# A change to a kernel

A Trainium2 kernel in Tile. Each change is traced through the code before it is run; then its result is given, and at the end why.

## The inputs

From the reference program:

~~~python
D_MODEL = 1024
BATCH = 1
SEQ = 1024
DEPTH = 1
NSA_HEADS = 8
NSA_KV_GROUPS = 2
NSA_HPG = NSA_HEADS // NSA_KV_GROUPS
NSA_HEAD_DIM = 64
NSA_WIDTH = NSA_HEADS * NSA_HEAD_DIM
NSA_KV_WIDTH = NSA_KV_GROUPS * NSA_HEAD_DIM
CMP_BLOCK = 32
CMP_STRIDE = 16
CMP_HIDDEN = 128
SLC_BLOCK = 64
SLC_TOPK = 16
WINDOW = 512
N_BRANCH = 3
FORCED_SCORE = 1.0e4
MLA_HEADS = 8
MLA_NOPE_DIM = 64
MLA_ROPE_DIM = 32
MLA_V_DIM = 64
MLA_WIDTH = MLA_HEADS * MLA_V_DIM
MLA_Q_RANK = 256
MLA_KV_RANK = 128
MIX_WIDTH = NSA_WIDTH + MLA_WIDTH
Q_BLOCK = 128
ROPE_THETA = 10000.0
NORM_EPS = 1e-6
NEG_INF = -1e30
IN_SIZES = (
    NSA_WIDTH,
    NSA_KV_WIDTH, NSA_KV_WIDTH,
    NSA_KV_WIDTH, NSA_KV_WIDTH,
    NSA_KV_WIDTH, NSA_KV_WIDTH,
    NSA_HEADS * N_BRANCH,
    NSA_WIDTH,
    MLA_Q_RANK,
    MLA_KV_RANK,
    MLA_ROPE_DIM,
    MLA_WIDTH,
)
IN_WIDTH = sum(IN_SIZES)
IN_OFFSETS = tuple(int(o) for o in np.cumsum(IN_SIZES)[:-1])
kernel_name = "hymba_nsa_mla_adaln_block"
def setup_inputs(seed: int = 0) -> dict:
    key = jax.random.key(seed)
    ks = jax.random.split(key, 20)
    f32 = jnp.float32
    L, D = DEPTH, D_MODEL
    def nrm(k, shape, fan_in, gain=1.0):
        return jax.random.normal(k, shape, f32) * (gain * fan_in ** -0.5)
    def gain(k, shape):
        return 1.0 + 0.02 * jax.random.normal(k, shape, f32)
    x = jax.random.normal(ks[0], (BATCH, SEQ, D), f32)
    c = jax.random.normal(ks[1], (BATCH, D), f32)
    offset = jax.random.randint(ks[2], (BATCH, 1), 0, 1024, dtype=jnp.int32)
    positions = offset + jnp.arange(SEQ, dtype=jnp.int32)[None, :]
    return {
        "x": x,
        "c": c,
        "positions": positions,
        "ada_w": nrm(ks[3], (L, D, 3 * D), D, 0.5),
        "ada_b": 0.01 * jax.random.normal(ks[4], (L, 3 * D), f32),
        "norm_g": gain(ks[5], (L, D)),
        "w_in": nrm(ks[6], (L, D, IN_WIDTH), D),
        "cmp_pos": 0.02 * jax.random.normal(ks[7], (L, CMP_BLOCK, NSA_HEAD_DIM), f32),
        "cmp_k_w1": nrm(ks[8], (L, CMP_BLOCK * NSA_HEAD_DIM, CMP_HIDDEN), CMP_BLOCK * NSA_HEAD_DIM),
        "cmp_k_w2": nrm(ks[9], (L, CMP_HIDDEN, NSA_HEAD_DIM), CMP_HIDDEN),
        "cmp_v_w1": nrm(ks[10], (L, CMP_BLOCK * NSA_HEAD_DIM, CMP_HIDDEN), CMP_BLOCK * NSA_HEAD_DIM),
        "cmp_v_w2": nrm(ks[11], (L, CMP_HIDDEN, NSA_HEAD_DIM), CMP_HIDDEN),
        "q_norm_g": gain(ks[12], (L, MLA_Q_RANK)),
        "w_q_up": nrm(ks[13], (L, MLA_Q_RANK, MLA_HEADS * (MLA_NOPE_DIM + MLA_ROPE_DIM)), MLA_Q_RANK),
        "kv_norm_g": gain(ks[14], (L, MLA_KV_RANK)),
        "w_kv_up": nrm(ks[15], (L, MLA_KV_RANK, MLA_HEADS * (MLA_NOPE_DIM + MLA_V_DIM)), MLA_KV_RANK),
        "w_out": nrm(ks[16], (L, MIX_WIDTH, D), MIX_WIDTH),
        "final_norm_g": gain(ks[17], (D,)),
    }
def setup_inputs(seed=0):
    import zlib
    import numpy as np
    out = dict(_drawn_inputs(seed))
    spreads = {}
    factors = {'ada_b': 8.0,
     'norm_g': 8.0,
     'cmp_pos': 8.0,
     'cmp_k_w1': 7.643,
     'cmp_k_w2': 7.547,
     'cmp_v_w1': 2.91,
     'q_norm_g': 8.0,
     'w_q_up': 3.309,
     'kv_norm_g': 8.0,
     'final_norm_g': 2.874}
    for name, (base, spread) in spreads.items():
        noise = np.random.default_rng([zlib.crc32(name.encode()), seed]).standard_normal(out[name].shape)
        drawn = base * np.exp(spread * noise) if base else spread * noise
        out[name] = __import__('jax').numpy.asarray(drawn.astype(out[name].dtype))
    for name, factor in factors.items():
        out[name] = (out[name] * factor).astype(out[name].dtype)
    return out
~~~

## The kernel

This version passes the check below. Parts that the changes do not touch are left out, as marked.

~~~python
import math
from contextlib import ExitStack
import numpy as np
import concourse.bass as bass
import concourse.tile as tile
from concourse import bass_isa, mybir
from concourse.masks import make_identity
from concourse._compat import with_exitstack
F32 = mybir.dt.float32
F32R = mybir.dt.float32r
F16 = mybir.dt.float16
BF16 = mybir.dt.bfloat16
I32 = mybir.dt.int32
AF = mybir.ActivationFunctionType
ALU = mybir.AluOpType
AX = mybir.AxisListType
PSUM = bass.MemoryType.PSUM
DRAM = bass.MemoryType.DRAM
P = 128
D = 1024
S = 1024
NT = S // P
KD = D // P
H = 8
G = 2
DH = 64
WIN_T = 512 // P
NCMP = 63
CPAD = 96
L_MIN = 2.0 ** -14
CSTR = 16
CBLK = 32
ROPE = 32
QR = 256
EPS = 1e-6
NEG = -1e30
FAR = -1e38
TINY = 1e-30
MAGIC = 12582912.0
TWO_PI = 2.0 * math.pi
# ... lines 41 to 43 left out
PI_LO = float(np.nextafter(np.float32(math.pi), np.float32(0)))
HALF_PI = float(np.float32(math.pi / 2))
NINV = 48
SC_NSA = DH ** -0.5
SC_MLA = 96.0 ** -0.5
FILLS = 36
DELAY = 3
GSTEP = 3
LAG = 3
SIDE = 16
NSETS = 4
MLA_LAG = 3
MLA_HB = 4
MLA_EB = 2
MLA_AHEAD = 2
MLA_WO = 27
WRING = 12
HB = 4
EB = 3
NSA_P = 0.0
MLAG = 1
ENGS = ("PE",)
NSA_L = 0.0
NSA_H = 0.3
MLA_L = 0.25
P_LOG = 11.0 * math.log(2.0)
V_TOP = 8192.0
O_Q, O_KC, O_KS, O_KW, O_ZN, O_CQ, O_CKV, O_ZM = 0, 512, 768, 1024, 1304, 1816, 2072, 2232
def f32(ap):
    return ap.bitcast(F32)
def rope_freqs():
    out = []
    for half in (DH // 2, ROPE // 2):
        e = -np.arange(half, dtype=np.float32) / np.float32(half)
        out.append((10000.0 ** e.astype(np.float64)).astype(np.float32))
    return np.concatenate(out)
@with_exitstack
def hybrid_block(ctx, tc, x, c, positions, ada_w, ada_b, norm_g, w_in, cmp_pos, cmp_k_w1, cmp_k_w2,
# ... lines 82 to 88 left out
    def pool(stack, name, side="left"):
        return stack.enter_context(tc.tile_pool(name=name, bufs=1, side=side, reuse_waits="tile"))
    keep = pool(ctx, "keep")
    ps_o = ctx.enter_context(tc.tile_pool(name="ps_o", bufs=1, space=PSUM))
    ps_stack = ExitStack()
    ps = [ps_stack.enter_context(tc.tile_pool(name="ps_a", bufs=1, space=PSUM, reuse_waits="tile"))]
    def next_psum(name):
        ps_stack.close()
        ps[0] = ps_stack.enter_context(tc.tile_pool(name=name, bufs=1, space=PSUM, reuse_waits="tile"))
    dram = ctx.enter_context(tc.tile_pool(name="dram", bufs=1, space=DRAM))
    def bank(tag, name, bufs):
        return ps[0].tile([P, 512], F32, tag=tag, name=name, bufs=bufs)
    def mm_bank(name):
        return bank("mm", name, 3)
    def mx_bank(name):
        return bank("mx", name, 3)
    def o_bank(name, i):
        return ps_o.tile([P, 512], F32, tag=f"o{i}", name=name, bufs=1)
    ident = keep.tile([P, P], F32, name="ident")
    make_identity(nc, ident)
    ones_pp = keep.tile([P, P], F32, name="ones_pp")
    nc.vector.memset(ones_pp, 1.0)
    mhalf = keep.tile([P, NT], F32, name="mhalf")
    nc.gpsimd.memset(mhalf, -0.5)
    cols = keep.tile([P, 64], F32, name="cols")
    ab = keep.tile([P, 2, KD], F32, name="ab")
    sc = keep.tile([P, KD], F32, name="sc")
    rcos = keep.tile([P, NT, ROPE], F32, name="rcos")
    rsin = keep.tile([P, NT, ROPE], F32, name="rsin")
    tcc = keep.tile([64, 64], F32, name="tcc")
    tsc = keep.tile([64, 64], F32, name="tsc")
    gate_bc = keep.tile([P, D], F32, name="gate_bc")
    sel = keep.tile([64, 3], F32, name="sel")
    vinv = keep.tile([P, 4], F32, name="vinv")
    vsc = keep.tile([P, 4], F32, name="vsc")
    z_dram = dram.tile([S, D], F32, name="z_dram")
    def rstd_of(dst, ss, n, width):
        v = keep.tile([P, width], F32, name="rv", tag=f"rv{width}", bufs=2)
        nc.vector.tensor_scalar(v, ss, 1.0 / n, EPS, op0=ALU.mult, op1=ALU.add)
        nc.gpsimd.tensor_tensor(dst, v, mhalf[:, :width], op=ALU.pow)
    def rope_to(dst, src, cos, sin, nh, half, pl, rows=P, eng=None, tw=256):
        w = 2 * half
        t1 = pl.tile([P, tw], F32, name="rt1", tag="rt1", bufs=2)[:, :nh * w].rearrange("p (h d) -> p h d", h=nh)
        t2 = pl.tile([P, tw], F32, name="rt2", tag="rt2", bufs=2)[:, :nh * w].rearrange("p (h d) -> p h d", h=nh)
        nc.vector.tensor_tensor(t1[:rows], src, cos[:, None, :].to_broadcast([rows, nh, w]), op=ALU.mult)
        nc.vector.tensor_tensor(t2[:rows, :, :half], src[:, :, half:],
                                sin[:, None, :half].to_broadcast([rows, nh, half]), op=ALU.mult)
        nc.vector.tensor_tensor(t2[:rows, :, half:], src[:, :, :half],
                                sin[:, None, half:].to_broadcast([rows, nh, half]), op=ALU.mult)
        (eng or nc.gpsimd).tensor_tensor(dst, t1[:rows], t2[:rows], op=ALU.add)
    def top_scale(i, mx):
        g = keep.tile([P, 1], F32, name="vmax", tag="vmax", bufs=2)
        nc.gpsimd.partition_all_reduce(g, mx, channels=P, reduce_op=bass_isa.ReduceOp.max)
        nc.vector.tensor_scalar(vinv[:, i:i + 1], g, TINY, 1.0 / V_TOP, op0=ALU.max, op1=ALU.mult)
        nc.vector.reciprocal(vsc[:, i:i + 1], vinv[:, i:i + 1])
    def split_v(dst, src, i):
        nc.scalar.activation(dst[..., :DH], src, AF.Copy, scale=vsc[:, i:i + 1])
        nc.vector.scalar_tensor_tensor(dst[..., DH + 1:], src, vsc[:, i:i + 1], dst[..., :DH],
                                       op0=ALU.mult, op1=ALU.subtract)
    w_r = w_in.rearrange("(k p) n -> p k n", p=P)
    WMAX = 288
    proj = ExitStack()
    hpool = pool(proj, "hpool", "right")
    hh = [hpool.tile([P, S], F32R, name=f"hh{k}") for k in range(KD)]
    hl = [hpool.tile([P, S], F32R, name=f"hl{k}") for k in range(KD)]
    wpool = pool(proj, "wpool", "right")
    def load_w(pl, c0, width, k2, tag, wmax, bufs, split):
        raw = pl.tile([P, 2, wmax], F32, name="wraw" + tag, tag="wraw" + tag, bufs=2)
        nc.sync.dma_start(raw[:, :, :width], w_r[:, 2 * k2:2 * k2 + 2, c0:c0 + width])
        pairs = []
        for j in range(2):
            whi = pl.tile([P, wmax], F32R, name="whi" + tag, tag="whi" + tag, bufs=bufs)
            wlo = pl.tile([P, wmax], F32R, name="wlo" + tag, tag="wlo" + tag, bufs=bufs)
            nc.scalar.activation(whi[:, :width], raw[:, j, :width], AF.Copy)
            split.tensor_tensor(wlo[:, :width], raw[:, j, :width], f32(whi[:, :width]), op=ALU.subtract)
            pairs.append((whi, wlo))
        return pairs
    early = ExitStack()
    tbl = pool(early, "tbl", "right")
    tcos = tbl.tile([P, NT, DH], F32, name="tcos")
    tsin = tbl.tile([P, NT, DH], F32, name="tsin")
    start = ExitStack()
    sp = pool(start, "sp")
    rows = sp.tile([64, P], F32, name="rows")
# ... lines 173 to 178 left out
    pos_i = sp.tile([8, P], I32, name="pos_i")
    nc.scalar.dma_start(pos_i, positions.rearrange("o (k p) -> (o k) p", p=P))
    posc_i = sp.tile([64, 1], I32, name="posc_i")
# ... lines 182 to 184 left out
    inv = sp.tile([P, NINV], F32, name="inv")
    nc.scalar.dma_start(inv, bass.AP(tensor=freqs.tensor, offset=freqs.offset, ap=[[0, P], [1, NINV]]))
    xnT = sp.tile([P, KD, S], F32, name="xnT")
    ssx = sp.tile([P, NT], F32, name="ssx")
    rsx = sp.tile([P, NT], F32, name="rsx")
# ... lines 190 to 193 left out
    for t in range(NT):
        xi = sp.tile([P, D], F32, name=f"x{t}", tag="x", bufs=4)
        nc.sync.dma_start(xi, x[t * P:(t + 1) * P, :])
        sq = sp.tile([P, D], BF16, name="sq", tag="sq", bufs=1)
# ... lines 198 to 212 left out
    sums = sp.tile([P, KD], F32, name="sums")
# ... lines 214 to 217 left out
    for k in range(KD):
        ad = sp.tile([P, KD, 2, P], F32, name="ad", tag="ad", bufs=2)
# ... lines 220 to 224 left out
        acc = sp.tile([P, 2, P], F32, name="acc", tag="acc", bufs=2)
# ... lines 226 to 235 left out
        hf32 = sp.tile([P, S], F32, name="hf32", tag="hf32", bufs=2)
# ... lines 237 to 251 left out
    pos_f = sp.tile([8, P], F32, name="pos_f")
# ... lines 253 to 255 left out
    posT = sp.tile([P, NT], F32, name="posT")
    nc.vector.tensor_copy(posT, pp[:, :8])
    posc = sp.tile([64, 1], F32, name="posc")
    nc.vector.tensor_copy(posc, posc_i)
    def trig(ang, k1):
        nc.vector.tensor_scalar(k1, ang, 1.0 / TWO_PI, MAGIC, op0=ALU.mult, op1=ALU.add)
        nc.vector.tensor_scalar(k1, k1, -MAGIC, None, op0=ALU.add)
        for cc in (C1, C2, C3):
            nc.vector.scalar_tensor_tensor(ang, k1, -cc, ang, op0=ALU.mult, op1=ALU.add)
        nc.vector.tensor_scalar(ang, ang, PI_LO, -PI_LO, op0=ALU.min, op1=ALU.max)
        nc.vector.scalar_tensor_tensor(k1, ang, -1.0, ang, op0=ALU.mult, op1=ALU.max)
        nc.vector.tensor_scalar(k1, k1, -1.0, HALF_PI, op0=ALU.mult, op1=ALU.add)
    ang = sp.tile([P, NT, NINV], F32, name="ang")
    cang = sp.tile([P, NT, NINV], F32, name="cang")
# ... lines 270 to 272 left out
    for lo, half, tc_, ts_ in ((0, 32, tcos, tsin), (32, 16, rcos, rsin)):
# ... lines 274 to 277 left out
    angc = sp.tile([64, 32], F32, name="angc")
    cangc = sp.tile([64, 32], F32, name="cangc")
# ... lines 280 to 287 left out
    lat = keepm.tile([P, NT, QR + P + ROPE], F32, name="lat")
# ... lines 289 to 291 left out
    ss_mla = keepm.tile([P, 2, NT], F32, name="ss_mla")
    nsa_s = ExitStack()
    keepn = pool(nsa_s, "keepn")
    qall = keepn.tile([P, G * NT, 512], F32R, name="qall")
    qc = [qall[:, (u % G) * NT + u // G] for u in range(NT * G)]
    ka = keepn.tile([P, 2, G, S], F32R, name="ka")
    hl24 = keepn.tile([P, NT * G, 24], F32R, name="hl24")
    v16 = keepn.tile([P, NT, 2, G, 2 * DH + 1], F16, name="v16")
    gl_sb = keepn.tile([P, NT, 24], F32, name="gl_sb")
    kac = keepn.tile([P, G, P], F32R, name="kac")
    kbc = keepn.tile([P, G, P], F32R, name="kbc")
    vc16 = keepn.tile([P, G, 2 * DH + 1], F16, name="vc16")
# ... lines 304 to 307 left out
        for hf in range(2):
# ... lines 309 to 318 left out
    def kv_evac(br):
        def f(t, pt):
            src = pt[:, 0:P].rearrange("p (g d) -> p g d", g=G)
            kt = pe.tile([P, G, DH], F32, name="kt", tag="kt", bufs=5)
            rope_to(kt, src, tcos[:, t], tsin[:, t], G, DH // 2, pe)
            kts[t] = kt
            nc.scalar.activation(v_sb[br][:, t], pt[:, P:2 * P].rearrange("p (g d) -> p g d", g=G), AF.Copy)
            if br == 1:
                nc.scalar.activation(gl_sb[:, t], pt[:, 2 * P:2 * P + 24], AF.Copy)
            if t % 4 == 3:
                pk = mx_bank(f"kT{br}_{t}")
                for i in range(4):
                    nc.tensor.transpose(pk[:, i * P:(i + 1) * P], kts.pop(t - 3 + i).rearrange("p g d -> p (g d)"), ident)
                ks = slice((t - 3) * P, (t + 1) * P)
                for g in range(G):
                    sv = pk[g * 64:(g + 1) * 64]
                    nc.scalar.activation(ka[:64, br, g, ks], sv, AF.Copy)
                    nc.vector.tensor_tensor(ka[64:, br, g, ks], sv, f32(ka[:64, br, g, ks]), op=ALU.subtract)
        return f
    def fill():
        pass
# ... lines 340 to 359 left out
    for br in range(2):
        mx = pe.tile([P, 1], F32, name="vmx", tag="vmx", bufs=2)
# ... lines 362 to 367 left out
    cpr = pe.tile([16, P], F32, name="cpr")
# ... lines 369 to 376 left out
    kcr = pe.tile([64, G, DH], F32, name="kcr")
    nc.vector.memset(kcr, 0.0)
    vcr = pe.tile([P, G, DH], F32, name="vcr")
    nc.vector.memset(vcr, 0.0)
    def compress(ci, w1, w2):
        w1r = w1[0].rearrange("(i p) n -> p i n", p=P)
        w2s = pe.tile([P, DH], F32, name="w2s", tag="w2s", bufs=2)
        nc.scalar.dma_start(w2s, w2[0])
        ph = mx_bank(f"hid{ci}")
        for i4 in range(4):
            w1s = pe.tile([P, 4, P], F32, name="w1s", tag="w1s", bufs=2)
# ... lines 388 to 393 left out
        hb = pe.tile([P, 1], F32, name="hb", tag="hb", bufs=2)
        nc.vector.tensor_copy(hb, ph[:, 128:129])
        hid = pe.tile([P, P], F32, name="hid", tag="hid", bufs=2)
# ... lines 397 to 400 left out
        src = pk[:NCMP, :G * DH].rearrange("n (g d) -> n g d", g=G)
# ... lines 402 to 412 left out
        else:
            nc.vector.tensor_copy(vcr[:NCMP], src)
            mx = pe.tile([P, 1], F32, name="vmx", tag="vmx", bufs=2)
# ... lines 416 to 421 left out
    def q_evac(g):
        def f(t, pt):
            src = pt[:, :256].rearrange("p (h d) -> p h d", h=4)
            qt = pe.tile([P, 4, DH], F32, name="qt", tag="qt", bufs=3)
            rope_to(qt, src, tcos[:, t], tsin[:, t], 4, DH // 2, pe)
            pq = mx_bank(f"qT{g}_{t}")
            for i in range(2):
                nc.tensor.transpose(pq[:, i * P:(i + 1) * P], qt[:, 2 * i:2 * i + 2].rearrange("p h d -> p (h d)"), ident)
            qv = qc[t * G + g].rearrange("p (i e n) -> p i e n", i=2, e=2)
            for e in range(2):
                sv = pq[e * 64:(e + 1) * 64, :256].rearrange("p (i n) -> p i n", i=2)
                nc.scalar.activation(qv[:64, :, e], sv, AF.Copy)
                nc.vector.tensor_tensor(qv[64:, :, e], sv, f32(qv[:64, :, e]), op=ALU.subtract)
        return f
    spans = ((0, 512, "zn"), (512, 768, "cq"), (768, 896, "ckv"), (896, 928, "kr"), (928, 1440, "zm"))
    def late_evac(c0):
        def f(t, pt):
            for lo, hi, kind in spans:
                a, b = max(lo, c0), min(hi, c0 + 288)
                if a >= b:
                    continue
                src, o, w = pt[:, a - c0:b - c0], a - lo, b - a
                if kind[0] == "z":
                    zt = pw.tile([P, 288], F32, name="zt", tag="zt", bufs=2)
                    nc.scalar.activation(zt[:, :w], src, AF.Silu)
                    dst = o + (512 if kind == "zm" else 0)
                    nc.scalar.dma_start(z_dram[t * P:(t + 1) * P, dst:dst + w], zt[:, :w])
                elif kind == "kr":
                    rope_to(kr_sb[:, t:t + 1], src.rearrange("p (o d) -> p o d", o=1), rcos[:, t], rsin[:, t],
                            1, ROPE // 2, pw, tw=32)
                else:
                    sq = pw.tile([P, 192], BF16, name="sqm", tag="sqm", bufs=2)
                    i = (2 if kind == "ckv" else 0) + (1 if o else 0)
                    nc.scalar.activation((cq_sb if kind == "cq" else ckv_sb)[:, t, o:o + w], src, AF.Copy)
                    nc.scalar.activation(sq[:, :w], src, AF.Square, accum_out=ssq[:, i, t:t + 1])
        return f
    def gate_steps():
        for hq in range(4):
            hs = slice(hq * 256, (hq + 1) * 256)
            gacc = pe.tile([P, 256], F32, name="gacc", tag="gacc", bufs=1)
            for kk in range(KD):
                gw = pe.tile([P, 256], F32, name="gw", tag="gw", bufs=3)
# ... lines 464 to 469 left out
            gb = pe.tile([P, 256], F32, name="gb", tag="gw", bufs=3)
# ... lines 471 to 476 left out
    def fill():
        steps[0] += 1
        if steps[0] % GSTEP == 0:
            next(gates_left, None)
# ... lines 481 to 484 left out
    for _ in gates_left:
# ... lines 486 to 488 left out
    kb = kbp.tile([P, 2, G, S], F32R, name="kb")
    for br in range(2):
# ... lines 491 to 493 left out
    ssq = pw.tile([P, 4, NT], F32, name="ssq")
    pm_s = ExitStack()
    pm = pool(pm_s, "pm", "right")
    def causal_mask(pl):
        m = pl.tile([P, 512], F32, name="causal")
        nc.gpsimd.memset(m, 0.0)
        nc.gpsimd.affine_select(m[:, 384:], m[:, 384:], pattern=[[-1, P]], compare_op=ALU.is_ge, fill=NEG,
                                base=0, channel_multiplier=1)
        return m
    causal = causal_mask(pm)
    edge = pm.tile([P, 256], F32, name="edge")
# ... lines 505 to 507 left out
    cmask = pm.tile([P, NT, 64], F32, name="cmask")
# ... lines 509 to 511 left out
    def max_piece(pl, dst, lhs, rhs, w, mask, name, new_bank=mx_bank):
        pm = new_bank(name)
        nc.tensor.matmul(pm[:, :w], lhs, rhs, start=True, stop=True)
        if mask is None:
            nc.vector.tensor_reduce(dst, pm[:, :w], axis=AX.X, op=ALU.max)
        else:
            junk = pl.tile([P, 512], BF16, name="junk", tag="junk", bufs=1)
            nc.vector.tensor_tensor_reduce(out=junk[:, :w], in0=pm[:, :w], in1=mask, scale=1.0, scalar=2.0 * NEG,
                                           op0=ALU.add, op1=ALU.max, accum_out=dst)
    def causal_pieces(q_end):
        if q_end <= 512:
            return [(0, q_end)]
        if q_end == 640:
            return [(0, 384), (384, 640)]
        return [(0, 512), (512, q_end)]
    def neg_split(pl, dst, mp, n, shift):
        nm = pl.tile([P, n], F32, name="nm", tag="nm", bufs=2)
        nc.vector.tensor_reduce(nm, mp, axis=AX.X, op=ALU.max, negate=True)
        nc.vector.tensor_scalar(dst[:, :n], nm, shift, None, op0=ALU.add)
        nc.vector.scalar_tensor_tensor(dst[:, n:], nm, shift, f32(dst[:, :n]), op0=ALU.add, op1=ALU.subtract)
    def drain(gen):
        for _ in gen:
            pass
    def maxes(u):
        t, g = divmod(u, G)
        mp = pm.tile([P, 3, 4, 2], F32, name="mp", tag="mp", bufs=2)
# ... lines 538 to 555 left out
    def all_maxes():
        for g in range(G):
            for t in range(NT):
                yield from maxes(t * G + g)
# ... lines 560 to 564 left out
    def prep(u, pl, bufs, pn):
        qa = pl.tile([P, 512], F32R, name=f"qa{u}", tag="qa", bufs=bufs)
        nc.sync.dma_start(f32(qa[:64]), f32(qc[u][:64]))
        nc.sync.dma_start(f32(qa[64:]), f32(qc[u][:64]))
        nc.tensor.transpose(pn[:24, :P], f32(hl24[:, u]), ident)
        mr = pl.tile([24, P], F32, name="mr", tag="mr", bufs=2)
        nc.vector.tensor_copy(mr, pn[:24, :P])
        for h in range(4):
            nc.sync.dma_start(f32(qc[u][:6, h * P:(h + 1) * P]), mr[h:24:4])
        staged[u] = qa
    def early_prep():
        pm_s.close()
        bm = pool(nsa_s, "bm")
        identr = bm.tile([P, P], F32R, name="identr")
        nc.vector.tensor_copy(identr, ident)
        dmr = bm.tile([P, P], F32R, name="dmr")
        cmr = bm.tile([P, NT, P], F32R, name="cmr")
        for t in range(-1, NT):
            mk = bm.tile([P, P], F32, name="mk", tag="mk", bufs=1)
            nc.gpsimd.memset(mk, 0.0)
            if t < 0:
                nc.gpsimd.affine_select(mk, mk, pattern=[[1, P]], compare_op=ALU.is_ge, fill=FAR, base=0, channel_multiplier=-1)
                nc.vector.tensor_copy(dmr, mk)
            else:
                nc.gpsimd.affine_select(mk, mk, pattern=[[1, P]], compare_op=ALU.is_ge, fill=FAR,
                                        base=t * P - (CBLK - 1), channel_multiplier=-CSTR)
                nc.gpsimd.memset(mk[CPAD:CPAD + 1], 0.0)
                nc.vector.tensor_copy(cmr[:, t], mk)
        for u in range(2):
            prep(u, bm, 2, mx_bank(f"nmT{u}"))
        pre.extend((identr, dmr, cmr))
    def fill():
        share[1] += share[0]
        while share[1] > 0.0:
            w = next(pieces, None)
            if w is None:
                if not pre:
                    early_prep()
                return
            share[1] -= w
# ... lines 605 to 607 left out
    for i in range(2):
        nc.vector.tensor_tensor(ss_mla[:, i], ssq[:, 2 * i], ssq[:, 2 * i + 1], op=ALU.add)
    drain(pieces)
    if not pre:
        early_prep()
    identr, dmr, cmr = pre
    proj.close()
    mixn = [None] * NT
    mixm = [None] * NT
# ... lines 617 to 619 left out
    def every(frac):
        return int((count[0] + 1) * frac + 0.5) > int(count[0] * frac + 0.5)
    def pv(po, c0, ph, pl, n, qs, v, start, stop):
        for j, (a, lo, hi) in enumerate(((ph, 0, 65), (ph, 65, 129), (pl, 0, 65))):
            nc.tensor.matmul(po[:, c0:c0 + hi - lo], a[:n, qs], v[:, lo:hi], start=start and j == 0, stop=stop and j == 2,
                             skip_group_check=True)
    npool = pool(nsa_s, "npool")
    emask = npool.tile([P, P], F32, name="emask")
    nc.gpsimd.memset(emask, 0.0)
    nc.gpsimd.affine_select(emask, emask, pattern=[[-1, P]], compare_op=ALU.is_gt, fill=FAR, base=0, channel_multiplier=1)
    emr = npool.tile([P, P], F32R, name="emr")
    nc.vector.tensor_copy(emr, emask)
    gates = npool.tile([P, NT, 24], F32, name="gates")
    nc.scalar.activation(gates, gl_sb, AF.Exp, scale=-1.0)
    nc.vector.tensor_scalar(gates, gates, 1.0, None, op0=ALU.add)
    nc.vector.reciprocal(gates, gates)
    gv = npool.tile([P, 3, NT, 8], F32, name="gv")
    for br in range(3):
        nc.vector.tensor_scalar(gv[:, br], gates.rearrange("p t (h b) -> p b t h", b=3)[:, (br + 1) % 3], vinv[:, br:br + 1],
                                None, op0=ALU.mult)
    accs, outs = {}, {}
    def merge(u, br):
        t, g = divmod(u, G)
        ov = outs.pop(br)[:, :260].rearrange("p (h d) -> p h d", h=4)
        cf = npool.tile([P, 4], F32, name="cf", tag="cf", bufs=4)
        nc.vector.reciprocal(cf, ov[:, :, DH])
        nc.vector.tensor_tensor(cf, cf, gv[:, br, t, g * 4:(g + 1) * 4], op=ALU.mult)
        o, cfb = ov[:, :, :DH], cf[:, :, None].to_broadcast([P, 4, DH])
        if u not in accs:
            accs[u] = npool.tile([P, 4, DH], F32, name="acc", tag="acc", bufs=2)
            nc.vector.tensor_tensor(accs[u], o, cfb, op=ALU.mult)
            return
        acc = accs[u]
        tmp = npool.tile([P, 4, DH], F32, name="tmp", tag="tmp", bufs=2)
        nc.vector.tensor_tensor(tmp, o, cfb, op=ALU.mult)
        nc.gpsimd.tensor_tensor(acc, acc, tmp, op=ALU.add)
        if br == 0:
            mv = mixn[t][:, g * 256:(g + 1) * 256].rearrange("p (h d) -> p h d", h=4)
            nc.gpsimd.tensor_tensor(mv, mv, acc, op=ALU.mult)
            if g == G - 1:
                nc.sync.dma_start(z_dram[t * P:(t + 1) * P, :512], mixn[t])
# ... lines 661 to 667 left out
    def scores(i):
        pS = ps[0].tile([P, 1024], F32, tag="s", name=f"s{i}", bufs=3)
        for n, (u, br, j, _, _) in enumerate(pairs[i]):
# ... lines 671 to 681 left out
    def exps(i, pS):
        Et = npool.tile([P, 1024], F32, name=f"E{i}", tag="E", bufs=EB)
        ph = npool.tile([P, 1024], F16, name=f"H{i}", tag="H", bufs=HB)
        nc.scalar.activation(Et, pS, AF.Exp, scale=SC_NSA)
        count[0] += 1
        on_dve = every(NSA_H)
        if not on_dve:
            nc.scalar.activation(ph, pS, AF.Exp, scale=SC_NSA)
        return Et, ph, on_dve
    def lows(i, Et, ph, on_dve):
        pl = npool.tile([P, 1024], F16, name=f"L{i}", tag="L", bufs=HB)
        if on_dve:
            nc.vector.tensor_copy(ph, Et)
        nc.gpsimd.tensor_tensor(pl[:, :512], Et[:, :512], ph[:, :512], op=ALU.subtract)
        nc.vector.tensor_tensor(pl[:, 512:], Et[:, 512:], ph[:, 512:], op=ALU.subtract)
        return ph, pl
    def weigh(i, ph, pl):
        done = []
        for n, (u, br, j, first, last) in enumerate(pairs[i]):
            g = u % G
            if first:
                outs[br] = o_bank(f"o{u}_{br}", 1 if br == 1 else 0)
            v = vc16[:, g] if br == 2 else v16[:, j, br, g]
            for h in range(4):
                pv(outs[br], h * 65, ph, pl, P, slice(n * 512 + h * P, n * 512 + (h + 1) * P), v, first and h == 0, last)
            if last:
                done.append((u, br))
        return done
    next_psum("ps_b")
    todo = list(range(2, NT * G))
    def prep_next(u):
        if todo and todo[0] <= u and 1 not in outs:
            prep(todo[0], npool, 4, o_bank(f"nmT{todo[0]}", 1))
            todo.pop(0)
    def load_mixed(t):
        mixn[t] = npool.tile([P, 512], F32, name=f"mixn{t}", tag="mixn", bufs=2)
        nc.sync.dma_start(mixn[t], z_dram[t * P:(t + 1) * P, :512])
    for u in (2, 3):
        prep_next(u)
    load_mixed(0)
    mr = ExitStack()
    rpool = pool(mr, "rpool", "right")
    kvh = rpool.tile([P, S], F32R, name="kvh")
    kvl = rpool.tile([P, S], F32R, name="kvl")
    cqh = [rpool.tile([P, S], F32R, name=f"cqh{k}") for k in range(2)]
    cql = [rpool.tile([P, S], F32R, name=f"cql{k}") for k in range(2)]
    wkh, wkl, wvh, wvl = [rpool.tile([P, H, 64], F32R, name=nm) for nm in ("wkh", "wkl", "wvh", "wvl")]
    wnh, wnl = [rpool.tile([P, 2, H, 64], F32R, name=nm) for nm in ("wnh", "wnl")]
    wrh, wrl = [rpool.tile([P, 2, 2, H, 32], F32R, name=nm) for nm in ("wrh", "wrl")]
    rs = rpool.tile([P, 2, NT], F32, name="rs")
    def split_w(hi, lo, src):
        nc.scalar.activation(hi, src, AF.Copy)
        nc.vector.tensor_tensor(lo, src, f32(hi), op=ALU.subtract)
    def kv_weights():
        raw = npool.tile([P, 1024], F32, name="wkvr", tag="E", bufs=EB).rearrange("p (h n) -> p h n", h=H)
        nc.sync.dma_start(raw, w_kv_up[0].rearrange("p (h n) -> p h n", h=H))
        split_w(wkh, wkl, raw[:, :, :64])
        split_w(wvh, wvl, raw[:, :, 64:])
        vb = npool.tile([P, 2], F32, name="vb")
        nc.vector.tensor_reduce(vb[:, 0:1], raw[:, :, 64:], axis=AX.XY, op=ALU.max, apply_absolute_value=True)
        nc.vector.tensor_scalar(vb[:, 1:2], cols[:, 42:43], vb[:, 0:1], None, op0=ALU.mult)
        nc.vector.scalar_tensor_tensor(vb[:, 0:1], vb[:, 1:2], -1.0, vb[:, 1:2], op0=ALU.mult, op1=ALU.max)
        nc.vector.tensor_scalar(vb[:, 0:1], vb[:, 0:1], 1.01 * P, None, op0=ALU.mult)
        top_scale(3, vb[:, 0:1])
    def q_weights(k):
        raw = npool.tile([P, 1024], F32, name=f"wqr{k}", tag="E", bufs=EB)[:, :768].rearrange("p (h n) -> p h n", h=H)
        nc.sync.dma_start(raw, w_q_up[0, k * P:(k + 1) * P].rearrange("p (h n) -> p h n", h=H))
        split_w(wnh[:, k], wnl[:, k], raw[:, :, :64])
        split_w(wrh[:, k, 0], wrl[:, k, 0], raw[:, :, 64:])
        for j in range(2):
            split_w(wrh[:, k, 1, :, j * 16:(j + 1) * 16], wrl[:, k, 1, :, j * 16:(j + 1) * 16],
                    raw[:, :, 80 - j * 16:96 - j * 16])
    def lat_rstd():
        rstd_of(rs[:, 0], ss_mla[:, 0], QR, NT)
        rstd_of(rs[:, 1], ss_mla[:, 1], P, NT)
    def lat_scale(t):
        nc.vector.tensor_scalar(ckv_sb[:, t], ckv_sb[:, t], rs[:, 1, t:t + 1], None, op0=ALU.mult)
        nc.vector.tensor_scalar(cq_sb[:, t], cq_sb[:, t], rs[:, 0, t:t + 1], None, op0=ALU.mult)
    def lat_turn(i, hf):
        dst_h, dst_l, src, gc = ((kvh, kvl, lambda t: ckv_sb[:, t], 42),
                                 (cqh[0], cql[0], lambda t: cq_sb[:, t, :P], 40),
                                 (cqh[1], cql[1], lambda t: cq_sb[:, t, P:], 41))[i]
        pt = o_bank(f"latT{i}_{hf}", 1)
        for j in range(4):
            nc.tensor.transpose(pt[:, j * P:(j + 1) * P], src(hf * 4 + j), ident)
        hs = slice(hf * 512, (hf + 1) * 512)
        nc.scalar.activation(dst_h[:, hs], pt, AF.Copy, scale=cols[:, gc:gc + 1])
        nc.vector.scalar_tensor_tensor(dst_l[:, hs], pt, cols[:, gc:gc + 1], f32(dst_h[:, hs]),
                                       op0=ALU.mult, op1=ALU.subtract)
    side = [lat_rstd, kv_weights, lambda: q_weights(0), lambda: q_weights(1)]
    side += [lambda t=t: lat_scale(t) for t in range(NT)]
    side += [lambda i=i, hf=hf: lat_turn(i, hf) for i in range(3) for hf in range(2)]
    n_pairs = len(pairs)
    loaded = set()
    s_of, e_of, p_of, m_of = {}, {}, {}, {}
    MANUAL = {mybir.EngineType[e] for e in ENGS}
    with tc.manual_schedule(engines=MANUAL):
        for i in range(n_pairs + LAG + 2):
            if i < n_pairs:
                s_of[i] = scores(i)
                e_of[i] = exps(i, s_of.pop(i))
            if 0 <= i - 1 < n_pairs:
                p_of[i - 1] = lows(i - 1, *e_of.pop(i - 1))
            for u, br in m_of.pop(i - MLAG, ()):
                merge(u, br)
            if 0 <= i - LAG < n_pairs:
                m_of[i] = weigh(i - LAG, *p_of.pop(i - LAG))
            if i < n_pairs:
                u = pairs[i][-1][0]
                before = len(todo)
                prep_next(u + 3)
                if i >= SIDE and len(todo) == before and 1 not in outs and side:
                    side.pop(0)()
                if u % G == 0 and u // G + 1 < NT and u // G not in loaded:
                    loaded.add(u // G)
                    load_mixed(u // G + 1)
# ... lines 798 to 800 left out
    next_psum("ps_c")
    m2pool = pool(ctx, "m2pool")
    mla = ExitStack()
    lpool = pool(mla, "lpool")
    for t in range(NT):
        mixm[t] = m2pool.tile([P, 512], F32, name=f"mixm{t}")
        nc.sync.dma_start(mixm[t], z_dram[t * P:(t + 1) * P, 512:])
    vm16 = lpool.tile([P, NT, H, 129], F16, name="vm16")
    qrs = lpool.tile([P, 2, S], F32R, name="qrs")
    khs, kls, qhs, qls = [], [], [], []
    def add_set(pl):
        i = len(khs)
        for tiles, nm, lo in ((khs, "kh", 64), (kls, "kl", 64), (qhs, "qh", 96), (qls, "ql", 96)):
            tiles.append(pl.tile([P, S], F32R, name=f"{nm}{i}"))
            if i:
                nc.sync.dma_start(f32(tiles[i][lo:]), f32(tiles[0][lo:]))
    add_set(lpool)
    identr = lpool.tile([P, P], F32R, name="identrm")
    nc.vector.tensor_copy(identr, ident)
    dmr = lpool.tile([P, P], F32R, name="dmrm")
    dmk = lpool.tile([P, P], F32, name="dmk")
# ... lines 822 to 824 left out
    def slot(name):
        return ps[0].tile([P, 1024], F32, tag="s", name=name, bufs=3)
    def put_rows(hi, lo, dst, src):
        nc.scalar.activation(hi[dst], src, AF.Copy)
        nc.vector.tensor_tensor(lo[dst], src, f32(hi[dst]), op=ALU.subtract)
# ... lines 830 to 833 left out
    def k_rot():
        pt = slot("krT")
        for t in range(NT):
            nc.tensor.transpose(pt[:32, t * P:(t + 1) * P], kr_sb[:, t], ident)
        put_rows(khs[0], kls[0], slice(64, 96), pt[:32])
    def kq_up(p, kind):
        pt = slot(f"kq{p}_{kind}")
        if kind == 0:
            wh, wl = [w[:, 2 * p:2 * p + 2].rearrange("p h d -> p (h d)") for w in (wkh, wkl)]
            todo = [(wh, kvh), (wh, kvl), (wl, kvh)]
        else:
            todo = []
            for k in range(2):
                wh, wl = [w[:, k, 2 * p:2 * p + 2].rearrange("p h d -> p (h d)") for w in (wnh, wnl)]
                todo += [(wh, cqh[k]), (wh, cql[k]), (wl, cqh[k])]
        for n, (a, b) in enumerate(todo):
            for hf in range(2):
                hs = slice(hf * 512, (hf + 1) * 512)
                nc.tensor.matmul(pt[:, hs], a, b[:, hs], start=(n == 0), stop=(n == len(todo) - 1))
        for i in range(2):
            z = (2 * p + i) % NSETS
            hi, lo = (khs[z], kls[z]) if kind == 0 else (qhs[z], qls[z])
            put_rows(hi, lo, slice(0, 64), pt[i * 64:(i + 1) * 64])
    def q_rot_rows(p):
        for i in range(2 * p % 4, 2 * p % 4 + 2):
            z = i % NSETS
            nc.sync.dma_start(f32(qhs[z][64:96]), f32(qrs[i * 32:(i + 1) * 32, 0]))
            nc.sync.dma_start(f32(qls[z][64:96]), f32(qrs[i * 32:(i + 1) * 32, 1]))
    tabs = []
    def q_tab(nm, tab):
        pt = slot("T" + nm)
        wide = upool.tile([P, NT, 4, ROPE], F32, name="wide", tag="wide", bufs=2)
        if tabs:
            nc.scalar.activation(wide, tab[:, :, None, :].to_broadcast([P, NT, 4, ROPE]), AF.Copy)
        else:
            nc.vector.tensor_copy(wide, tab[:, :, None, :].to_broadcast([P, NT, 4, ROPE]))
        for t in range(NT):
            nc.tensor.transpose(pt[:, t * P:(t + 1) * P], wide[:, t].rearrange("p h d -> p (h d)"), ident)
        turned = upool.tile([P, S], F32, name=nm)
        nc.scalar.activation(turned, pt, AF.Copy)
        tabs.append(turned)
    def q_rot(grp, hf):
        hs = slice(hf * 512, (hf + 1) * 512)
        pt = slot(f"qr{grp}_{hf}")
        for o in range(2):
            n = 0
            for k in range(2):
                wh, wl = [w[:, k, o, grp * 4:grp * 4 + 4].rearrange("p h d -> p (h d)") for w in (wrh, wrl)]
                for a, b in ((wh, cqh[k]), (wh, cql[k]), (wl, cqh[k])):
                    nc.tensor.matmul(pt[:, o * 512:(o + 1) * 512], a, b[:, hs], start=(n == 0), stop=(n == 5))
                    n += 1
        t1 = upool.tile([P, 512], F32, name="qt1", tag="qt1", bufs=2)
        t2 = upool.tile([P, 512], F32, name="qt2", tag="qt2", bufs=2)
        nc.vector.tensor_tensor(t1, pt[:, :512], tabs[0][:, hs], op=ALU.mult)
        nc.vector.tensor_tensor(t2, pt[:, 512:], tabs[1][:, hs], op=ALU.mult)
        nc.gpsimd.tensor_tensor(t1, t1, t2, op=ALU.add)
        nc.scalar.activation(qrs[:, 0, hs], t1, AF.Copy)
        nc.vector.tensor_tensor(qrs[:, 1, hs], t1, f32(qrs[:, 0, hs]), op=ALU.subtract)
    def v_up(t2):
        pt = slot(f"vu{t2}")
        for j in range(2):
            t = 2 * t2 + j
            ts = slice(t * P, (t + 1) * P)
            for n, (a, b) in enumerate(((kvh, wvh), (kvh, wvl), (kvl, wvh))):
                nc.tensor.matmul(pt[:, j * 512:(j + 1) * 512], a[:, ts], b.rearrange("p h d -> p (h d)"),
                                 start=(n == 0), stop=(n == 2))
        split_v(vm16[:, 2 * t2:2 * t2 + 2], pt.rearrange("p (t h d) -> p t h d", t=2, h=H), 3)
    peaks = {}
    def max_m(h, ts):
        kh, qh = khs[h % NSETS], qhs[h % NSETS]
        if h not in peaks:
            peaks[h] = lpool.tile([P, NT], F32, name=f"peak{h}", tag="peak", bufs=2)
        pt = slot(f"mm{h}_{ts[0]}")
# ... lines 907 to 911 left out
        for t, off in zip(ts, offs):
            w = (t + 1) * P
            junk = lpool.tile([P, 1024], BF16, name="junk", tag="junk", bufs=1)
            nc.vector.tensor_tensor_reduce(out=junk[:, :w], in0=pt[:, off:off + w], in1=causal[:, 1024 - w:], scale=1.0,
                                           scalar=2.0 * NEG, op0=ALU.add, op1=ALU.max, accum_out=peaks[h][:, t:t + 1])
    def max_rows(h):
        hl2 = lpool.tile([P, 2 * NT], F32R, name="hl2", tag="hl2", bufs=2)
# ... lines 919 to 921 left out
        nm = lpool.tile([P, NT], F32, name="nm", tag="nm", bufs=2)
# ... lines 923 to 926 left out
        mrow = lpool.tile([2 * NT, P], F32, name="mrow", tag="mrow", bufs=2)
# ... lines 928 to 933 left out
        for hf in range(2):
            todo = [(j, max(0, j - 4 * hf) * P) for j in range(4 * hf + 4)]
            tasks += [(h, hf, todo[i:i + 2]) for i in range(0, len(todo), 2)]
    def scores_m(i):
        h, hf, blks = tasks[i]
# ... lines 939 to 956 left out
        ph = hpool2.tile([P, 1024], F16, name=f"mH{i}", tag="H", bufs=MLA_HB)
        pl = hpool2.tile([P, 1024], F16, name=f"mL{i}", tag="L", bufs=MLA_HB)
# ... lines 959 to 961 left out
        if cut:
            nc.gpsimd.tensor_tensor(pl[:, :cut], Et[:, :cut], ph[:, :cut], op=ALU.subtract)
        if cut < off:
            nc.vector.tensor_tensor(pl[:, cut:off], Et[:, cut:off], ph[:, cut:off], op=ALU.subtract)
        return spans, ph, pl
    po_of = {}
    def merge_m(h, hf):
        ov = po_of.pop(hf)[:, :260].rearrange("p (t d) -> p t d", t=4)
        cf = lpool.tile([P, 4], F32, name="mcf", tag="mcf", bufs=4)
        nc.vector.reciprocal(cf, ov[:, :, 64])
        nc.vector.tensor_scalar(cf, cf, vinv[:, 3:4], None, op0=ALU.mult)
        for i in range(4):
            mv = mixm[hf * 4 + i][:, h * 64:(h + 1) * 64]
            nc.vector.scalar_tensor_tensor(mv, ov[:, i, :64], cf[:, i:i + 1], mv, op0=ALU.mult, op1=ALU.mult)
    def weigh_m(i, spans, ph, pl):
        h, hf, _ = tasks[i]
        for j, c0, off, n in spans:
            if j == 0:
                po_of[hf] = o_bank(f"mo{h}_{hf}", hf)
            for q in range(n // P):
                tq = c0 // P + q
                pv(po_of[hf], tq * 65, ph, pl, P, slice(off + q * P, off + (q + 1) * P), vm16[:, j, h],
                   j == 0 and q == 0, j == 4 * hf + 3)
        if spans[-1][0] == 4 * hf + 3:
            merge_m(h, hf)
    woh = [[None] * KD, [None] * KD]
    wol = [[None] * KD, [None] * KD]
    def load_wo(pl, hf):
        for k in range(KD):
            woh[hf][k] = pl.tile([P, 512], F32R, name=f"woh{hf}_{k}")
            wol[hf][k] = pl.tile([P, 512], F32R, name=f"wol{hf}_{k}")
            wr = pl.tile([P, 512], F32, name="wor", tag="wor", bufs=2)
            nc.sync.dma_start(wr, w_out[k * P:(k + 1) * P, hf * 512:(hf + 1) * 512])
            nc.scalar.activation(woh[hf][k], wr, AF.Copy)
            (nc.vector if k % 2 else nc.gpsimd).tensor_tensor(wol[hf][k], wr, f32(woh[hf][k]), op=ALU.subtract)
            yield
    turns = [(7,), (6, 0), (5, 1), (4, 2), (3,)]
    leads = []
    def peak_leads(h):
        return [(lambda ts=ts: max_m(h, ts)) for ts in turns]
# ... lines 1002 to 1005 left out
    hpool2 = None
# ... lines 1007 to 1030 left out
        hpool2 = pool(mla, "hpool2")
# ... lines 1032 to 1041 left out
        for _ in range(MLA_AHEAD):
# ... lines 1043 to 1071 left out
    gf = op.tile([P, D], F32, name="gf")
    nc.sync.dma_start(gf, bass.AP(tensor=final_norm_g.tensor, offset=final_norm_g.offset, ap=[[0, P], [1, D]]))
    ssy = op.tile([P, NT], F32, name="ssy")
    rsy = op.tile([P, NT], F32, name="rsy")
    mT, ys = {}, {}
    def out_half(t, hf):
        if hf == 0:
            mh = op.tile([P, D], F32R, name="mh", tag="mh", bufs=4)
            ml = op.tile([P, D], F32R, name="ml", tag="ml", bufs=4)
            mixn[t] = op.tile([P, 512], F32, name=f"mixo{t}", tag="mixo", bufs=3)
            nc.sync.dma_start(mixn[t], z_dram[t * P:(t + 1) * P, :512])
            for q4 in range(2):
                pt = mx_bank(f"mT{t}_{q4}")
                for i in range(4):
                    k = q4 * 4 + i
                    nc.tensor.transpose(pt[:, i * P:(i + 1) * P], (mixn, mixm)[k // 4][t][:, k % 4 * P:(k % 4 + 1) * P], ident)
                hs = slice(q4 * 512, (q4 + 1) * 512)
                nc.scalar.activation(mh[:, hs], pt, AF.Copy)
                nc.vector.tensor_tensor(ml[:, hs], pt, f32(mh[:, hs]), op=ALU.subtract)
            mT[t] = (mh, ml)
            xr = op.tile([P, D], F32, name="xr", tag="xr", bufs=2)
            nc.sync.dma_start(xr, x[t * P:(t + 1) * P, :])
            ys[t] = (op.tile([P, D], F32, name="y", tag="y", bufs=4), xr)
        mh, ml = mT[t]
        y, xr = ys[t]
        hs = slice(hf * 512, (hf + 1) * 512)
        po = mm_bank(f"out{t}_{hf}")
        n = 0
# ... lines 1100 to 1106 left out
        if hf == 1:
            sq = op.tile([P, D], BF16, name="sqy", tag="sqy", bufs=1)
# ... lines 1109 to 1121 left out
_INS = ['x', 'c', 'positions', 'ada_w', 'ada_b', 'norm_g', 'w_in', 'cmp_pos', 'cmp_k_w1', 'cmp_k_w2',
        'cmp_v_w1', 'cmp_v_w2', 'q_norm_g', 'w_q_up', 'kv_norm_g', 'w_kv_up', 'w_out', 'final_norm_g']
def kernel(**inputs):
# ... lines 1125 to 1129 left out
    for name, a in given:
        arrays[f"in_{name}_dram"] = a
        args.append(nc.dram_tensor(f"in_{name}_dram", a.shape, mybir.dt.from_np(a.dtype), kind="ExternalInput").ap())
    args.append(nc.dram_tensor("out_0_dram", (1, S, D), F32, kind="ExternalOutput").ap())
# ... lines 1134 to 1138 left out
~~~

## The check

Each version is built for the chip and then run in the instruction-level simulator with its race detector on. The run must end, and the outputs must be finite and agree with the reference within bounds. A version can fail by a data race, a semaphore race, a deadlock, NaN or inf, wrong values, a read of memory that it has not written, or a refusal by the build. The simulator fills memory that was never written with NaN and refuses most reads of bytes that still belong to an earlier tile. Tile gives a tile its slot at its first write; tiles of one tag take their slots in the order in which the code first writes them, while other ready work may be reordered; a deadlock over slots is found when the kernel is built.

## Change 1, to the kernel above

~~~diff
--- before.py
+++ after.py
@@ -121,6 +121,7 @@
     sel = keep.tile([64, 3], F32, name="sel")
     vinv = keep.tile([P, 4], F32, name="vinv")
     vsc = keep.tile([P, 4], F32, name="vsc")
+    mix_dram = dram.tile([S, 512], F32, name="mix_dram")
     z_dram = dram.tile([S, D], F32, name="z_dram")
     def rstd_of(dst, ss, n, width):
         v = keep.tile([P, width], F32, name="rv", tag=f"rv{width}", bufs=2)
@@ -612,8 +613,7 @@
         early_prep()
     identr, dmr, cmr = pre
     proj.close()
-    mixn = [None] * NT
-    mixm = [None] * NT
+    mixes = {}
     att = ExitStack()
     epool = pool(att, "epool", "right")
     count = [0]
@@ -637,7 +637,7 @@
     for br in range(3):
         nc.vector.tensor_scalar(gv[:, br], gates.rearrange("p t (h b) -> p b t h", b=3)[:, (br + 1) % 3], vinv[:, br:br + 1],
                                 None, op0=ALU.mult)
-    accs, outs = {}, {}
+    outs, begun = {}, set()
     def merge(u, br):
         t, g = divmod(u, G)
         ov = outs.pop(br)[:, :260].rearrange("p (h d) -> p h d", h=4)
@@ -645,19 +645,18 @@
         nc.vector.reciprocal(cf, ov[:, :, DH])
         nc.vector.tensor_tensor(cf, cf, gv[:, br, t, g * 4:(g + 1) * 4], op=ALU.mult)
         o, cfb = ov[:, :, :DH], cf[:, :, None].to_broadcast([P, 4, DH])
-        if u not in accs:
-            accs[u] = npool.tile([P, 4, DH], F32, name="acc", tag="acc", bufs=2)
-            nc.vector.tensor_tensor(accs[u], o, cfb, op=ALU.mult)
+        if t not in mixes:
+            mixes[t] = npool.tile([P, 512], F32, name=f"mixn{t}", tag="mixn", bufs=2)
+        mv = mixes[t][:, g * 256:(g + 1) * 256].rearrange("p (h d) -> p h d", h=4)
+        if u not in begun:
+            begun.add(u)
+            nc.vector.tensor_tensor(mv, o, cfb, op=ALU.mult)
             return
-        acc = accs[u]
         tmp = npool.tile([P, 4, DH], F32, name="tmp", tag="tmp", bufs=2)
         nc.vector.tensor_tensor(tmp, o, cfb, op=ALU.mult)
-        nc.gpsimd.tensor_tensor(acc, acc, tmp, op=ALU.add)
-        if br == 0:
-            mv = mixn[t][:, g * 256:(g + 1) * 256].rearrange("p (h d) -> p h d", h=4)
-            nc.gpsimd.tensor_tensor(mv, mv, acc, op=ALU.mult)
-            if g == G - 1:
-                nc.sync.dma_start(z_dram[t * P:(t + 1) * P, :512], mixn[t])
+        nc.gpsimd.tensor_tensor(mv, mv, tmp, op=ALU.add)
+        if br == 0 and g == G - 1:
+            nc.sync.dma_start(mix_dram[t * P:(t + 1) * P, :], mixes.pop(t))
     blocks = []
     for u in range(NT * G):
         t = u // G
@@ -713,12 +712,8 @@
         if todo and todo[0] <= u and 1 not in outs:
             prep(todo[0], npool, 4, o_bank(f"nmT{todo[0]}", 1))
             todo.pop(0)
-    def load_mixed(t):
-        mixn[t] = npool.tile([P, 512], F32, name=f"mixn{t}", tag="mixn", bufs=2)
-        nc.sync.dma_start(mixn[t], z_dram[t * P:(t + 1) * P, :512])
     for u in (2, 3):
         prep_next(u)
-    load_mixed(0)
     mr = ExitStack()
     rpool = pool(mr, "rpool", "right")
     kvh = rpool.tile([P, S], F32R, name="kvh")
@@ -772,7 +767,6 @@
     side += [lambda t=t: lat_scale(t) for t in range(NT)]
     side += [lambda i=i, hf=hf: lat_turn(i, hf) for i in range(3) for hf in range(2)]
     n_pairs = len(pairs)
-    loaded = set()
     s_of, e_of, p_of, m_of = {}, {}, {}, {}
     MANUAL = {mybir.EngineType[e] for e in ENGS}
     with tc.manual_schedule(engines=MANUAL):
@@ -792,9 +786,6 @@
                 prep_next(u + 3)
                 if i >= SIDE and len(todo) == before and 1 not in outs and side:
                     side.pop(0)()
-                if u % G == 0 and u // G + 1 < NT and u // G not in loaded:
-                    loaded.add(u // G)
-                    load_mixed(u // G + 1)
     for f in side:
         f()
     nsa_s.close()
@@ -802,9 +793,7 @@
     m2pool = pool(ctx, "m2pool")
     mla = ExitStack()
     lpool = pool(mla, "lpool")
-    for t in range(NT):
-        mixm[t] = m2pool.tile([P, 512], F32, name=f"mixm{t}")
-        nc.sync.dma_start(mixm[t], z_dram[t * P:(t + 1) * P, 512:])
+    mixm = m2pool.tile([P, NT, 512], F32, name="mixm")
     vm16 = lpool.tile([P, NT, H, 129], F16, name="vm16")
     qrs = lpool.tile([P, 2, S], F32R, name="qrs")
     khs, kls, qhs, qls = [], [], [], []
@@ -850,10 +839,18 @@
             for hf in range(2):
                 hs = slice(hf * 512, (hf + 1) * 512)
                 nc.tensor.matmul(pt[:, hs], a, b[:, hs], start=(n == 0), stop=(n == len(todo) - 1))
+        if p == 0:
+            for i in range(2):
+                hi, lo = (khs[i], kls[i]) if kind == 0 else (qhs[i], qls[i])
+                put_rows(hi, lo, slice(0, 64), pt[i * 64:(i + 1) * 64])
+            return
+        hi = hpool2.tile([P, 1024], F32R, name=f"kqh{p}_{kind}", tag="kqh", bufs=1)
+        lo = hpool2.tile([P, 1024], F32R, name=f"kql{p}_{kind}", tag="kql", bufs=1)
+        put_rows(hi, lo, slice(0, P), pt)
         for i in range(2):
             z = (2 * p + i) % NSETS
-            hi, lo = (khs[z], kls[z]) if kind == 0 else (qhs[z], qls[z])
-            put_rows(hi, lo, slice(0, 64), pt[i * 64:(i + 1) * 64])
+            for dst, src in ((khs[z], hi), (kls[z], lo)) if kind == 0 else ((qhs[z], hi), (qls[z], lo)):
+                nc.sync.dma_start(f32(dst[:64]), f32(src[i * 64:(i + 1) * 64]))
     def q_rot_rows(p):
         for i in range(2 * p % 4, 2 * p % 4 + 2):
             z = i % NSETS
@@ -888,7 +885,7 @@
         nc.vector.tensor_tensor(t2, pt[:, 512:], tabs[1][:, hs], op=ALU.mult)
         nc.gpsimd.tensor_tensor(t1, t1, t2, op=ALU.add)
         nc.scalar.activation(qrs[:, 0, hs], t1, AF.Copy)
-        nc.vector.tensor_tensor(qrs[:, 1, hs], t1, f32(qrs[:, 0, hs]), op=ALU.subtract)
+        nc.gpsimd.tensor_tensor(qrs[:, 1, hs], t1, f32(qrs[:, 0, hs]), op=ALU.subtract)
     def v_up(t2):
         pt = slot(f"vu{t2}")
         for j in range(2):
@@ -969,10 +966,8 @@
         ov = po_of.pop(hf)[:, :260].rearrange("p (t d) -> p t d", t=4)
         cf = lpool.tile([P, 4], F32, name="mcf", tag="mcf", bufs=4)
         nc.vector.reciprocal(cf, ov[:, :, 64])
-        nc.vector.tensor_scalar(cf, cf, vinv[:, 3:4], None, op0=ALU.mult)
-        for i in range(4):
-            mv = mixm[hf * 4 + i][:, h * 64:(h + 1) * 64]
-            nc.vector.scalar_tensor_tensor(mv, ov[:, i, :64], cf[:, i:i + 1], mv, op0=ALU.mult, op1=ALU.mult)
+        nc.vector.scalar_tensor_tensor(mixm[:, hf * 4:hf * 4 + 4, h * 64:(h + 1) * 64], ov[:, :, :64], vinv[:, 3:4],
+                                       cf[:, :, None].to_broadcast([P, 4, 64]), op0=ALU.mult, op1=ALU.mult)
     def weigh_m(i, spans, ph, pl):
         h, hf, _ = tasks[i]
         for j, c0, off, n in spans:
@@ -1078,13 +1073,17 @@
         if hf == 0:
             mh = op.tile([P, D], F32R, name="mh", tag="mh", bufs=4)
             ml = op.tile([P, D], F32R, name="ml", tag="ml", bufs=4)
-            mixn[t] = op.tile([P, 512], F32, name=f"mixo{t}", tag="mixo", bufs=3)
-            nc.sync.dma_start(mixn[t], z_dram[t * P:(t + 1) * P, :512])
+            mix = op.tile([P, D], F32, name=f"mix{t}", tag="mix", bufs=3)
+            zt = op.tile([P, D], F32, name=f"z{t}", tag="z", bufs=2)
+            nc.sync.dma_start(mix[:, :512], mix_dram[t * P:(t + 1) * P, :])
+            nc.sync.dma_start(zt, z_dram[t * P:(t + 1) * P, :])
+            nc.gpsimd.tensor_tensor(mix[:, :512], mix[:, :512], zt[:, :512], op=ALU.mult)
+            nc.vector.tensor_tensor(mix[:, 512:], mixm[:, t], zt[:, 512:], op=ALU.mult)
             for q4 in range(2):
                 pt = mx_bank(f"mT{t}_{q4}")
                 for i in range(4):
                     k = q4 * 4 + i
-                    nc.tensor.transpose(pt[:, i * P:(i + 1) * P], (mixn, mixm)[k // 4][t][:, k % 4 * P:(k % 4 + 1) * P], ident)
+                    nc.tensor.transpose(pt[:, i * P:(i + 1) * P], mix[:, k * P:(k + 1) * P], ident)
                 hs = slice(q4 * 512, (q4 + 1) * 512)
                 nc.scalar.activation(mh[:, hs], pt, AF.Copy)
                 nc.vector.tensor_tensor(ml[:, hs], pt, f32(mh[:, hs]), op=ALU.subtract)
~~~

### Trace

1. The diff, in order.
 - New DRAM tile `mix_dram` [S, 512].
 - `mixn`, `mixm` lists and `accs` go; `mixes`, `begun` come.
 - `merge`: accumulates into half of a [P, 512] tile (tag "mixn", bufs 2) rather than an "acc" tile, has no gate product, and stores to `mix_dram`.
 - `load_mixed`, its two calls and `loaded` go.
 - `mixm` becomes one tile [P, NT, 512] in `m2pool`; its eight loads of z go.
 - `kq_up`: for p >= 1 it evacuates 128 rows into "kqh"/"kql" (`hpool2`, bufs 1), then four DMAs.
 - `q_rot`: one subtraction moves from Vector to GpSimd.
 - `merge_m`: five instructions after the reciprocal become one.
 - `out_half`: loads the mix and all of z, multiplies, then transposes.

2. `merge` by hand, t=0. For u=0 (g=0), the first merged branch finds `0 not in mixes`, makes the tile, takes columns 0:256, and writes them by `nc.vector.tensor_tensor(mv, o, cfb, op=ALU.mult)`. Later branches do `tmp` on Vector and `mv += tmp` on GpSimd. For u=1 (g=1) the same tile is found and columns 256:512 are first written by the multiply, because `begun` is keyed by u, not t. Thus each half is initialised before it is added to. The store reads all 512 columns.

3. Is every branch of both groups in the tile before the store? The store fires at `br == 0 and g == G - 1`, and `mixes.pop(t)` follows. A later merge for that t would create a fresh tile and leave half of it unwritten. The removed code finished u only at `br == 0` as well, taking it for the last branch, and stored at the same condition after both groups' products. The block list itself is partly unprinted, but the loop printed is `for u in range(NT * G)`, so u=2t comes before u=2t+1; branches 0 and 2 also share output bank 0, and `outs` is keyed by branch, so a u cannot overtake another on branch 0. The condition keeps its meaning.

4. Slots of "mixn", bufs 2. Tile t=2 needs the slot of t=0, whose last access is the store at u=1. By the time u=4 merges, u=1 has long been emitted. At a boundary, u=2 may merge its first branch while the store at u=1 is still pending: two live tiles, two slots. For t=7, t=5 must be stored; it is. No wait here points at later code, so no cycle. The removed loads had made a DMA the first write of each tile; now the first writer is the Vector multiply, which needs no earlier content.

5. DRAM order. `z_dram[:, :512]` was formerly overwritten by the mix; now it keeps silu(z), written by `late_evac` on the scalar queue, with 288-column chunks covering 0:512 for "zn" and 512:1024 for "zm". `out_half` reads all 1024 columns of it. `mix_dram` rows t*128 onward are written by the sync DMA in `merge` and read in `out_half`. Queue order would not make this safe, since the Trainium skill states that two DMAs through one engine are not ordered and the completion semaphore must be waited for. Both are tiles of a Tile DRAM pool, so the read-after-write is tracked and given that wait.

6. Are the removed z loads compensated arithmetically? NSA: formerly z * acc; now acc stored, and `mix[:, :512] * zt[:, :512]` later. MLA: formerly mixm held z in columns 512:1024 and was multiplied by the output; now `mixm[:, t] * zt[:, 512:]`. Each gate is applied exactly once. The transposes take k=0..3 from the NSA half and k=4..7 from the MLA half, equal to the earlier `(mixn, mixm)[k // 4]`.

7. `merge_m`: `ov[:, :, :64]` is [P, 4, 64] in PSUM with row step 65; the scalar is `vinv[:, 3:4]`; in1 is `cf` broadcast over 64. The output is `mixm[:, hf*4:hf*4+4, h*64:(h+1)*64]`, also [P, 4, 64]. One tensor input lies in PSUM, which Vector permits. The value is ov * vinv / sum, as before in another order. Magnitudes: V_TOP 8192 with weights bounded near 2^11 leaves fp32 far from overflow. Over h=0..7 and hf=0,1 the writes cover all 8 tiles by 512 columns, so `out_half` reads no unwritten byte.

8. `kq_up`, kind 0, p=0: both halves go directly to sets 0 and 1. For p=1, the hi tile takes all 128 PSUM rows, lo the difference; then sets z=2 and 3 get `src[0:64]` and `src[64:128]` into rows 0:64. For p=2, z=0 and 1; for p=3, z=2 and 3. Head mapping equals `(2 * p + i) % NSETS` of before. Source and destination are F32R viewed as F32 on both sides, so no cast is made, and sync may carry it; `q_rot_rows` already moves such bytes this way.

9. Does bufs=1 on "kqh" jam? The kind-1 copy needs the kind-0 tile released, that is, its two DMAs done. Those DMAs wait for the matmuls of the heads that last used set z: for p=2, heads 0 and 1. The old `put_rows` had the same write-after-read wait, at the same place in program order. Every access to a kqh tile is emitted in the same call, so the next tile waits only on earlier instructions. PE order is manual, but the PSUM slot is now freed by the two copies without waiting for the heads. The cycle does not form.

10. Is `hpool2` set when `kq_up(p >= 1)` runs? It is `None` first and then `hpool2 = pool(mla, "hpool2")`; the calls between are left out. The p == 0 exemption suits calls before that line; that p=1 comes after it is not visible. No printed call contradicts it.

11. Space. `hpool2` grows by 2 * 4096 = 8 KiB per partition. `mixm` stays 16 KiB. The `op` pool grows by 3*4096 - 3*2048 + 2*4096 = 14 KiB. The visible tiles of the MLA phase are heavy: four sets of 16 KiB, `rpool` about 48 KiB, H/L 16 KiB, `vm16` 16.1 KiB, qrs 8 KiB, mixm 16 KiB. Where the later sets, `keepm` and the output weights live and die is left out, so the total cannot be formed. This remains an open risk of a refusal.

12. `q_rot`: GpSimd now reads t1 and qrs[:, 0], both SBUF, and writes qrs[:, 1]; no PSUM operand. Its add into t1 crosses ACT before the subtraction, and each instruction touches the same partitions per core. In `out_half` the GpSimd product is in place on SBUF, following its two loads, with equal index. Legal.

13. Leftover names: `mixn`, `accs`, `loaded` have no printed remaining reader; `mix` and `zt` are local to `out_half`. Whether unprinted lines mention them cannot be read.

14. Weighing: the dataflow, gates, slots and waits close. The riskiest new access is the kqh-to-set DMA over rows still used by an earlier head, closed by Tile's write-after-read tracking on `dst[:64]`. What stays open is the 8 KiB in the MLA phase and the time of binding of `hpool2`. The forecast is a pass, with a build refusal for space as the main alternative.

Verdict before the run: it passes the check (chance of passing: 72 in 100).

### Result

The version passed the check.

## Why change 1 passed

A near version read memory that it had not written, or went out of bounds:

~~~text
RuntimeError: Attempt to read data for sbuf tensor mixn0_5130 (id: 869) accessed memory that's potentially conflicting with
  - hh1_92 (line 153, id: 21)
~~~

From that version to this one:

~~~diff
--- before.py
+++ after.py
@@ -638,5 +638,5 @@
         nc.vector.tensor_scalar(gv[:, br], gates.rearrange("p t (h b) -> p b t h", b=3)[:, (br + 1) % 3], vinv[:, br:br + 1],
                                 None, op0=ALU.mult)
-    outs = {}
+    outs, begun = {}, set()
     def merge(u, br):
         t, g = divmod(u, G)
@@ -649,5 +649,6 @@
             mixes[t] = npool.tile([P, 512], F32, name=f"mixn{t}", tag="mixn", bufs=2)
         mv = mixes[t][:, g * 256:(g + 1) * 256].rearrange("p (h d) -> p h d", h=4)
-        if br == 1:
+        if u not in begun:
+            begun.add(u)
             nc.vector.tensor_tensor(mv, o, cfb, op=ALU.mult)
             return
~~~

It could most easily have broken at the first write of each half of the "mixn" tile, whose removed `load_mixed` DMA used to fill all 512 columns. The add `nc.gpsimd.tensor_tensor(mv, mv, tmp, op=ALU.add)` reads `mv`, so some branch must store first. Here `if u not in begun:` makes whichever branch of u merges first do `nc.vector.tensor_tensor(mv, o, cfb, op=ALU.mult)` and return. The set is keyed by u, so the second group initialises its own 256 columns of the shared tile.

The near version tested `if br == 1:` instead. A branch other than 1 that merged first would then go to the add and read bytes nobody had stored. The message fits: the read of `mixn0_5130` met bytes still belonging to `hh1_92`, a tile of the `hpool` that `proj.close()` had released. The reader is likely that GpSimd add for t=0; the message names neither the instruction nor the branch, and the block order is left out. The deciding rule, from the check as stated, is that the simulator refuses most reads of bytes still belonging to an earlier tile. The removed code was protected by `if u not in accs:`, also an arrival test.

On a chip. No chip run of this version is shown, and a pass in the simulator leaves that open.

The trace in hindsight. The forecast was right. Step 2 decided it: it followed "the first merged branch" and noted that `begun` is keyed by u, which is what the near version lacked. One clause of step 9 is too strong: it says the PSUM slot is freed "without waiting for the heads", but with `bufs=1` the kind-1 copies of p=2 and p=3 need the kind-0 DMAs done, and those wait for the earlier heads, as the same step says. Those waits are on earlier instructions, so its conclusion stands. Step 11's numbers recount: 8 KiB in `hpool2`, 14 KiB in `op`, 48 KiB in `rpool`. Steps 3, 10, 11 and 13 rested partly on left-out lines. Step 9's "PE order is manual" is a guess for the MLA phase, since the printed `manual_schedule` block surrounds the NSA loop. The result settles the doubts over space, the time at which `hpool2` is bound, and leftover names. Step 14 named another access as the riskiest.

To carry over. When an accumulator moves into a tile that a load used to fill, check that the storing write is the contribution that arrives first for that slice, not a fixed branch number that may arrive later.
